# A change to a kernel

A Trainium2 kernel in raw Bass for eight cores. Each change is traced through the code before it is run; then its result is given, and at the end why.

## The inputs

From the reference program:

~~~python
D_MODEL = 1024
BATCH = 8
SEQ = 8192
DEPTH = 2
HEAD_DIM = 64
SWA_Q_HEADS = 8
SWA_KV_HEADS = 2
SWA_WINDOW = 128
FOX_HEADS = 8
BLOCK = 128
D_FF = 2816
CONV_WIDTH = 3
LN_EPS = 1e-5
NEG_INF = -1e30
FOX_GATE_BIAS_INIT = 3.0
DEEPNORM_ALPHA = (2 * DEPTH) ** 0.25
DEEPNORM_BETA = (8 * DEPTH) ** -0.25
SWA_Q = SWA_Q_HEADS * HEAD_DIM
SWA_KV = SWA_KV_HEADS * HEAD_DIM
FOX_W = FOX_HEADS * HEAD_DIM
SPLIT_SIZES = (SWA_Q, SWA_KV, SWA_KV, FOX_W, FOX_W, FOX_W, FOX_HEADS, D_MODEL, D_MODEL)
N_IN = SWA_Q + 2 * SWA_KV + 3 * FOX_W + FOX_HEADS + 2 * D_MODEL
kernel_name = "hybrid_swa_sink_fox_gated_convffn_deepnorm"
def setup_inputs(seed: int = 0) -> dict:
    key = jax.random.key(seed)
    ks = jax.random.split(key, 16)
    f32 = jnp.float32
    L = DEPTH
    beta = DEEPNORM_BETA
    x = jax.random.normal(ks[0], (BATCH, SEQ, D_MODEL), f32)
    ln_mix_g = 1.0 + 0.02 * jax.random.normal(ks[1], (L, D_MODEL), f32)
    ln_mix_b = 0.02 * jax.random.normal(ks[2], (L, D_MODEL), f32)
    col_scale = np.ones((N_IN,), np.float32)
    va0 = SWA_Q + SWA_KV
    col_scale[va0:va0 + SWA_KV] = beta
    vb0 = SWA_Q + 2 * SWA_KV + 2 * FOX_W
    col_scale[vb0:vb0 + FOX_W] = beta
    w_in = jax.random.normal(ks[3], (L, D_MODEL, N_IN), f32) * (D_MODEL ** -0.5) * jnp.asarray(col_scale)
    bias_off = np.zeros((N_IN,), np.float32)
    f0 = SWA_Q + 2 * SWA_KV + 3 * FOX_W
    bias_off[f0:f0 + FOX_HEADS] = FOX_GATE_BIAS_INIT
    b_in = 0.02 * jax.random.normal(ks[4], (L, N_IN), f32) + jnp.asarray(bias_off)
    attn_sinks = 0.5 * jax.random.normal(ks[5], (L, SWA_Q_HEADS), f32)
    w_proj_a = jax.random.normal(ks[6], (L, SWA_Q, D_MODEL), f32) * (SWA_Q ** -0.5) * beta
    w_proj_b = jax.random.normal(ks[7], (L, FOX_W, D_MODEL), f32) * (FOX_W ** -0.5) * beta
    w_out = jax.random.normal(ks[8], (L, D_MODEL, D_MODEL), f32) * (D_MODEL ** -0.5) * beta
    ln_ffn_g = 1.0 + 0.02 * jax.random.normal(ks[9], (L, D_MODEL), f32)
    ln_ffn_b = 0.02 * jax.random.normal(ks[10], (L, D_MODEL), f32)
    w_ffn_in = jax.random.normal(ks[11], (L, D_MODEL, 2 * D_FF), f32) * (D_MODEL ** -0.5) * beta
    conv_w = jax.random.normal(ks[12], (L, CONV_WIDTH, D_FF), f32) * (CONV_WIDTH ** -0.5)
    conv_b = 0.02 * jax.random.normal(ks[13], (L, D_FF), f32)
    w_ffn_out = jax.random.normal(ks[14], (L, D_FF, D_MODEL), f32) * (D_FF ** -0.5) * beta
    return {"x": x, "ln_mix_g": ln_mix_g, "ln_mix_b": ln_mix_b, "w_in": w_in, "b_in": b_in,
            "attn_sinks": attn_sinks, "w_proj_a": w_proj_a, "w_proj_b": w_proj_b, "w_out": w_out,
            "ln_ffn_g": ln_ffn_g, "ln_ffn_b": ln_ffn_b, "w_ffn_in": w_ffn_in, "conv_w": conv_w,
            "conv_b": conv_b, "w_ffn_out": w_ffn_out}
~~~

## The kernel

This version passes the check below. Parts that the changes do not touch are left out, as marked.

~~~python
from collections import deque
from contextlib import ExitStack
import numpy as np
import concourse.bass as bass
import concourse.mybir as mybir
from concourse.bass_utils import run_bass_kernel_spmd
F32 = mybir.dt.float32
BF16 = mybir.dt.bfloat16
AF = mybir.ActivationFunctionType
ALU = mybir.AluOpType
D = 1024
S = 8192
DEPTH = 2
TT = 512
KC = 8
DFF = 2816
FC = DFF // 128
ALPHA = float((2 * DEPTH) ** 0.25)
# ... lines 19 to 28 left out
class Eng:
# ... lines 30 to 33 left out
    def wait(self, *toks):
        for tok in toks:
            if tok is None:
                continue
            if isinstance(tok, list):
                self.wait(*tok)
                continue
            so, v = tok
            if self.waited.get(id(so), 0) >= v:
                continue
            self.waited[id(so)] = v
            self.e.wait_ge(so.sem, v)
    def sig(self, ins):
        self.s.cnt += 1
        ins.then_inc(self.s.sem, 1)
        return (self.s, self.s.cnt)
    def dma(self, out, in_, so, **kw):
        so.cnt += 16
        self.e.dma_start(out=out, in_=in_, **kw).then_inc(so.sem, 16)
        return (so, so.cnt)
class Ring:
    def __init__(self, bufs):
        self.bufs = bufs
        self.free = [None] * len(bufs)
        self.i = 0
    def get(self):
        idx = self.i % len(self.bufs)
        self.i += 1
        return idx, self.bufs[idx], self.free[idx]
def build_program():
    NT = S // TT
    NB = S // 128
    nc = bass.Bass("TRN2", target_bir_lowering=False)
    def din(name, shape, dt=F32):
        return nc.dram_tensor(name, list(shape), dt, kind="ExternalInput").ap()
    def dscr(name, shape, dt):
        return nc.dram_tensor(name, list(shape), dt, kind="Internal").ap()
    xf = din("xf", [NT, 128, KC, TT])
    w1f_in = din("w1f", [DEPTH, 128, 13, KC, 128])
# ... lines 73 to 79 stand in the diff
    b_g = din("b_g", [DEPTH, 128, 16])
    snk = din("snk", [DEPTH, 2, 1, 4])
    ln_in = din("ln", [DEPTH, 128, 4, KC])
    cw_in = din("cw", [DEPTH, 128, 3, FC])
# ... lines 84 to 88 left out
    outT = nc.dram_tensor("outT", [NT, 128, KC, TT], F32, kind="ExternalOutput").ap()
    HB = [dscr(f"HB{l}", [NT, 128, KC, TT], BF16) for l in range(DEPTH)]
    H2 = dscr("H2", [NT, 128, KC, TT], F32)
    W1F = dscr("W1F", [128, 13, KC, 128], BF16)
# ... lines 93 to 99 stand in the diff
    VBP = dscr("VBP", [4, 128, NB, 192], BF16)
    KP = dscr("KP", [8, 3, S], BF16)
    QP = dscr("QP", [8, 3, S], BF16)
    ED = dscr("ED", [8, S], F32)
    OAT = dscr("OAT", [NT, 128, 4, TT], BF16)
    PE = Eng(nc, nc.tensor, "pe")
    ACT = Eng(nc, nc.scalar, "act")
    DVE = Eng(nc, nc.vector, "dve")
    POOL = Eng(nc, nc.gpsimd, "pool")
    SP = Eng(nc, nc.sync, "sp")
# ... lines 110 to 115 left out
    def so(name):
        if name not in sems:
            sems[name] = SemObj(nc, name)
        return sems[name]
# ... lines 120 to 131 left out
    CR = T_("CR", [128, NT + 1, 8], F32)
    t0 = SP.dma(identf[:], c_ident, so("c0"))
# ... lines 134 to 140 stand in the diff
    nc.vector.memset(CR[:, 0, :], 0.0)
    t_const = DVE.sig(nc.vector.memset(tiny[:], 0.0))
    for E in ENGS:
        E.wait(t_const)
    def barrier(extra=()):
        toks = list(extra)
        toks.append(ACT.sig(act(out=tiny[0:1, 0:1], in_=tiny[0:1, 4:5], func=AF.Identity)))
        toks.append(DVE.sig(nc.vector.memset(tiny[0:1, 1:2], 0.0)))
        toks.append(POOL.sig(nc.gpsimd.memset(tiny[0:1, 2:3], 0.0)))
# ... lines 150 to 165 stand in the diff
            w1f = A("w1f", [128, 13, KC, 128], BF16)
            w1v = A("w1v", [128, KC, 648], BF16)
            bq = A("bq", [128, 13], F32)
            bv = A("bv", [128, 648], F32)
            hb = [A(f"hb{i}", [128, KC, TT], BF16) for i in range(2)]
# ... lines 171 to 191 left out
            banks = Ring([es.enter_context(nc.psum_tensor(uniq(f"pa{i}"), [128, 512], F32)) for i in range(2)])
            sps = es.enter_context(nc.psum_tensor(uniq("pas"), [128, 2, 1024], F32))
            ssl = Ring([sps[:, 0, :], sps[:, 1, :]])
            o0 = es.enter_context(nc.psum_tensor(uniq("pao0"), [128, 512], F32))
            o1 = es.enter_context(nc.psum_tensor(uniq("pao1"), [128, 512], F32))
# ... lines 197 to 216 stand in the diff
            SP.dma(skt[0:64, :], snk[l, 1].partition_broadcast(64), so_b)
# ... lines 218 to 220 left out
            ld_tok = [None, None]
# ... lines 222 to 234 stand in the diff
                    else:
                        wt[c] = SP.dma(w1v[:], W1V, so("w1b_13"))
# ... lines 237 to 250 left out
            o_free = [None, None]
            zt_free = [None]
            c_prev = [None]
            def proj(c, T):
                bi, bank, bfree = banks.get()
                PE.wait(bfree, wt[c], ld_tok[T % 2])
# ... lines 257 to 259 left out
            def stage_a(n, kcur, kprv, qt, t_q):
                b = n % 4
                out = []
                for which in ((0, 1) if n > 0 else (1,)):
# ... lines 264 to 277 left out
                    DVE.wait(t_s, afree)
# ... lines 279 to 281 left out
                    ACT.wait(t_a, pfree)
# ... lines 283 to 286 left out
            def stage_pv(n, parts, t_v):
                PE.wait(t_v, o_free[0], o_free[1])
# ... lines 289 to 295 left out
            def stage_n1(t_o):
                di, dn, dfree = denr.get()
                DVE.wait(t_o, dfree)
# ... lines 299 to 305 left out
                ACT.wait(t_l, rfree)
# ... lines 307 to 309 left out
            def stage_n2(n, ri, rt, t_r, oai, oat, oafree):
                b = n % 4
                qs = slice(b * 128, (b + 1) * 128)
                DVE.wait(t_r, oafree)
# ... lines 314 to 327 left out
            for T in range(NT):
# ... lines 329 to 336 left out
                ACT.wait(t_mm, kfree)
                t_q = ACT.sig(act(out=kt[:], in_=bank[:], func=AF.Identity, bias=bq[:, 4:5], scale=1.0))
                banks.free[bi] = t_q
                for c in range(4):
                    bi, bank, t_mm = proj(c, T)
                    ACT.wait(t_mm, qfree)
# ... lines 343 to 354 left out
                for b in range(4):
                    bi, bank, bfree = banks.get()
                    PE.wait(bfree, wt[13])
# ... lines 358 to 390 left out
                for b in range(4):
                    n = 4 * T + b
                    parts_n = stage_a(n, (kt, vt), kprv, qt, t_q)
                    for c2 in range(2):
# ... lines 395 to 397 left out
                        ACT.wait(t_mm, sbfree)
# ... lines 399 to 415 left out
                        if b == 0 and c2 == 1:
                            bi, bank, bfree = banks.get()
                            PE.wait(bfree, t_lf)
# ... lines 419 to 431 left out
                        if b == 1 and c2 == 1:
                            bi, bank, bfree = banks.get()
                            PE.wait(bfree, t_dt)
                            t_tr = PE.sig(mm(bank[0:32, 0:128], lhsT=dt_[:].rearrange("p b h -> p (b h)"), rhs=identf[:], start=True, stop=True))
                            hi, (kp, qp, r1, r2, ed), hfree = csr.get()
                            DVE.wait(t_tr, hfree)
                            t_1 = DVE.sig(nc.vector.tensor_copy(out=kp[:, 0, :], in_=bank[0:32, 0:128]))
                            DVE.wait(t_1)
                            t_2 = DVE.sig(nc.vector.tensor_tensor(out=r1[:], in0=bank[0:32, 0:128], in1=kp[:, 0, :], op=ALU.subtract))
                            DVE.wait(t_2)
                            t_3 = DVE.sig(nc.vector.tensor_copy(out=kp[:, 1, :], in_=r1[:]))
                            DVE.wait(t_3)
# ... lines 444 to 448 left out
                            ACT.wait(t_tr, t_2, hfree)
# ... lines 450 to 453 left out
                            for b2 in range(4):
                                ts = slice(T * TT + b2 * 128, T * TT + (b2 + 1) * 128)
                                ps = slice(b2 * 8, (b2 + 1) * 8)
                                SP.dma(KP[:, :, ts], kp[ps], so(f"pash{hi}"))
                                SP.dma(QP[:, :, ts], qp[ps], so(f"pash{hi}"))
                                tk = SP.dma(ED[:, ts], ed[ps], so(f"pash{hi}"))
# ... lines 460 to 465 stand in the diff
                kar.free[(ki + 2) % 3] = t_mm
                var.free[(vi + 2) % 3] = t_mm
            pn, parts, tv, oai_, oat_, oaf_ = pend_pv
            t_o = stage_pv(pn, parts, tv)
            stage_n2(pn, *stage_n1(t_o), oai_, oat_, oaf_)
            barrier(list(stores.values()))
    def phase_b(l):
        hres = xf if l == 0 else H2
        hdst = outT if l == DEPTH - 1 else H2
        with ExitStack() as es:
# ... lines 476 to 478 left out
            hb = A("hb", [128, KC, TT], BF16)
            oab = A("oab", [128, 4, TT], BF16)
            ob = [A(f"ob{i}", [128, 4, TT], BF16) for i in range(2)]
            mg = A("mg", [128, KC, TT], BF16)
            hb1 = A("hb1", [128, KC, TT], BF16)
            actb = A("actb", [128, FC, TT], BF16)
            gbr = Ring([A(f"gb{i}", [128, TT + 2], F32) for i in range(2)])
            tr = Ring([A(f"t{i}", [128, TT], F32) for i in range(3)])
            thr = Ring([A(f"th{i}", [128, TT], F32) for i in range(2)])
            sqr = Ring([A(f"sq{i}", [128, TT], F32) for i in range(2)])
            tmr = Ring([A(f"tm{i}", [128, TT], F32) for i in range(2)])
            acc_r = A("accr", [128, TT], F32)
# ... lines 491 to 498 stand in the diff
            lnp = A("lnp", [128, 4, KC], F32)
            cwt = A("cwt", [128, 3, FC], F32)
            cbt = A("cbt", [128, FC], F32)
# ... lines 502 to 504 left out
            pr = Ring([A(f"fp{i}", [128, 2, TT], BF16) for i in range(3)])
# ... lines 506 to 511 stand in the diff
            sps = es.enter_context(nc.psum_tensor(uniq("fS"), [128, 2, 2, 512], F32))
            ssl = Ring([sps[:, 0], sps[:, 1]])
            oA = es.enter_context(nc.psum_tensor(uniq("fOA"), [128, 512], F32))
            oB = es.enter_context(nc.psum_tensor(uniq("fOB"), [128, 512], F32))
            banks = Ring([es.enter_context(nc.psum_tensor(uniq(f"pb{i}"), [128, 512], F32)) for i in range(2)])
# ... lines 517 to 525 left out
            t_i = DVE.sig(nc.vector.memset(halo[1][:], 0.0))
            DVE.wait(t_b)
# ... lines 528 to 541 stand in the diff
            wnext = [0]
            wuse = [0]
# ... lines 544 to 550 stand in the diff
                    if any(wbusy[a:a + units]):
                        return
# ... lines 553 to 558 stand in the diff
                    wpos[0] = a + units
                    wnext[0] += 1
            def wget():
                i = wuse[0]
                wuse[0] += 1
                view, tk, a, units = winfo.pop(i)
                return view, tk, (a, units)
            def wdone(span, tok):
                a, units = span
                for u in range(a, a + units):
                    wfree[u] = tok
                    wbusy[u] = False
                wfetch()
# ... lines 572 to 582 left out
            pp_free = [None, None]
# ... lines 584 to 590 stand in the diff
            def load_chunk(i):
# ... lines 592 to 628 left out
            def fox_tile(T):
# ... lines 630 to 645 left out
                Q = qt[T % 2]
                s_out = {}
                def emit_s(ui):
# ... lines 649 to 675 left out
                    ACT.wait(t_s, pfree)
# ... lines 677 to 685 left out
                def emit_pv(ui):
# ... lines 687 to 693 left out
                    if first:
                        PE.wait(o_free[0], o_free[1])
                    PE.wait(t_p)
                    mm(oA[:, c0:TT], lhsT=vch[s][:, jj, 0:128], rhs=pb[:, 0, c0:TT], start=first, stop=fin)
                    t_o = PE.sig(mm(oB[:, c0:TT], lhsT=vch[s][:, jj, 64:192], rhs=pb[:, 1, c0:TT], start=first, stop=fin))
                    pr.free[pi] = t_o
                    if jj == CB - 1 or j == 4 * T + 3:
                        ch_free[s] = t_o
                        load_chunk(ci + 2)
                    if j == 4 * T - 1:
# ... lines 704 to 710 stand in the diff
                        e_free[0] = t_e
                        load_e(i + 1)
# ... lines 713 to 747 stand in the diff
                for ui in range(n + LOOK):
# ... lines 749 to 755 left out
                    if bgq:
                        bgq.popleft()()
                    yield cost
                while bgq:
                    bgq.popleft()()
# ... lines 761 to 767 stand in the diff
            oa_free = [None]
# ... lines 769 to 773 left out
            hb1_free = [None]
# ... lines 775 to 786 stand in the diff
                SP.wait(hb_free[0], oa_free[0])
                hb_tok[0] = SP.dma(hb[:], HB[l][T], so("pbhb"))
# ... lines 789 to 794 left out
            def stats_chunk(h, m, t_r):
                qi, sq, qfree = sqr.get()
                ACT.wait(t_r, qfree)
                t_q = ACT.sig(act(out=sq[:], in_=h[:, m, :], func=AF.Square))
                if m == 0:
                    DVE.wait(t_r, acc["pe"])
                    acc["ar"] = DVE.sig(nc.vector.tensor_copy(out=acc_r[:], in_=h[:, 0, :]))
                    POOL.wait(t_q, acc["pe"])
                    acc["aq"] = POOL.sig(nc.gpsimd.tensor_copy(out=acc_q[:], in_=sq[:]))
                else:
                    DVE.wait(t_r, acc["ar"])
                    acc["ar"] = DVE.sig(nc.vector.tensor_tensor(out=acc_r[:], in0=acc_r[:], in1=h[:, m, :], op=ALU.add))
# ... lines 807 to 813 stand in the diff
                b2, k2, f2 = banks.get()
                PE.wait(acc["aq"], f2)
                t_2 = PE.sig(mm(k2[:], lhsT=onesf[:], rhs=acc_q[:], start=True, stop=True))
                acc["pe"] = t_2
                DVE.wait(t_1)
                t_m = DVE.sig(nc.vector.tensor_scalar(out=mean_s[:], in0=k1[:], scalar1=1.0 / D, scalar2=None, op0=ALU.mult))
                banks.free[b1] = t_m
                DVE.wait(t_m)
                t_v = DVE.sig(nc.vector.tensor_tensor(out=var_s[:], in0=mean_s[:], in1=mean_s[:], op=ALU.mult))
                DVE.wait(t_v, t_2)
                t_v = DVE.sig(nc.vector.scalar_tensor_tensor(out=var_s[:], in0=k2[:], scalar=1.0 / D, in1=var_s[:], op0=ALU.mult, op1=ALU.subtract))
# ... lines 825 to 871 stand in the diff
                        if l < DEPTH - 1:
                            hi, hs, hfree = hst.get()
                            POOL.wait(t_o, hfree)
                            t_h = POOL.sig(nc.gpsimd.tensor_copy(out=hs[:], in_=h[:, m - 1, :]))
                            SP.wait(t_h)
                            hst.free[hi] = SP.dma(HB[l + 1][T, :, m - 1, :], hs[:], so(f"pbhs{hi}"))
                            stores[("hs", hi)] = hst.free[hi]
                            fr.append(t_h)
                        h_free[T % 2] = fr
# ... lines 881 to 887 stand in the diff
                return ins
            def gp(T):
                O = ob[T % 2]
                for m in range(KC):
                    view, wtok, span = wget()
                    PE.wait(wtok, hb_tok[0], oa_tok[0])
                    pair = []
                    for x in range(2):
# ... lines 896 to 902 stand in the diff
                        ACT.wait(t_g, hfree)
                        t_th = ACT.sig(act(out=th[:], in_=bank[:], func=AF.Tanh, bias=bg[:, 8 * x + m:8 * x + m + 1], scale=0.5))
                        banks.free[bi] = t_th
                        tick()
                        yield 4.0
                        bi, bank, bfree = banks.get()
                        src = oab if x == 0 else O
                        if x == 1 and m == 0:
                            PE.wait(ob_tok[T])
                        PE.wait(bfree)
                        t_y = PE.sig(group(view, 16 + 4 * x, src, 4, bank, 0, 4))
                        ti, tb, tfree = tr.get()
                        DVE.wait(t_y, t_th, tfree)
# ... lines 916 to 919 left out
                        tick()
                        yield 4.0
                    wdone(span, t_y)
# ... lines 923 to 928 stand in the diff
                load_hb(T + 1)
            def dense_iter(T):
                h = hbuf[T % 2]
                for m in range(KC):
                    view, wtok, span = wget()
# ... lines 934 to 940 stand in the diff
                    DVE.wait(t_mm, h_tok[T % 2])
# ... lines 942 to 991 stand in the diff
                    banks.free[bi] = t_ge
                    POOL.wait(gfree)
                    t_hl = POOL.sig(nc.gpsimd.tensor_copy(out=gb[:, 0:2], in_=hin[:, f, :]))
                    ti, tb, tfree = tr.get()
                    POOL.wait(t_ge, tfree)
# ... lines 997 to 1028 stand in the diff
                    wdone(span, t_mm)
                    DVE.wait(t_mm)
                    t_r = DVE.sig(nc.vector.scalar_tensor_tensor(out=h[:, m, :], in0=h[:, m, :], scalar=2.0 * ALPHA, in1=bank[:], op0=ALU.mult, op1=ALU.add))
                    banks.free[bi] = t_r
                    stats_chunk(h, m, t_r)
# ... lines 1034 to 1042 stand in the diff
                la = lb = True
                while la or lb:
# ... lines 1045 to 1059 left out
            for _ in fox_tile(0):
                pass
# ... lines 1062 to 1067 stand in the diff
                    for _ in dense_iter(T):
                        pass
            barrier(list(stores.values()))
# ... lines 1071 to 1090 left out
def host_layout(inputs):
    f = lambda a: np.ascontiguousarray(np.asarray(a, dtype=np.float32))
    w_in, b_in = f(inputs["w_in"]), f(inputs["b_in"])
    L = w_in.shape[0]
# ... lines 1095 to 1101 left out
    w1v = parts(w_in[:, :, vcols]).transpose(0, 2, 1, 3)
    blk = lambda w, nm: parts(w).reshape(L, -1, 128, nm, 128).transpose(0, 3, 2, 1, 4)
# ... lines 1104 to 1110 stand in the diff
        wfo=flat(blk(f(inputs["w_ffn_out"]), KC)),
        b_q=fm(b_in[:, fcols]), b_v=f(b_in[:, vcols].reshape(L, 1, 648)), b_g=fm(b_in[:, O_GA:O_GA + 2048]),
# ... lines 1113 to 1121 left out
    common.update(c_ident=ident, c_negm=negm, c_tri=tri, c_swam=swam)
# ... lines 1123 to 1130 left out
~~~

## The check

Each version is built for the chip and then run in the instruction-level simulator with its race detector on. The run must end, and the outputs must be finite and agree with the reference within bounds. A version can fail by a data race, a semaphore race, a deadlock, NaN or inf, wrong values, a read of memory that it has not written, or a refusal by the build. The simulator fills memory that was never written with NaN and refuses most reads of bytes that still belong to an earlier tile.

## Change 1, to the kernel above

~~~diff
--- before.py
+++ after.py
@@ -73,7 +73,7 @@
     w1v_in = din("w1v", [DEPTH, 128, KC, 648])
     wpost_in = din("wpost", [DEPTH, KC, 128, 24 * 128])
     wo_in = din("wo", [DEPTH, KC, 128, 8 * 128])
-    wf_in = din("wf", [DEPTH, FC, 128, 16 * 128])
+    wf_in = din("wf", [DEPTH, 2 * FC, 128, 8 * 128])
     wfo_in = din("wfo", [DEPTH, KC, 128, FC * 128])
     b_q = din("b_q", [DEPTH, 128, 13])
     b_v = din("b_v", [DEPTH, 1, 648])
@@ -93,7 +93,7 @@
     W1V = dscr("W1V", [128, KC, 648], BF16)
     WPOST = dscr("WPOST", [DEPTH, KC, 128, 24 * 128], BF16)
     WO = dscr("WO", [DEPTH, KC, 128, 8 * 128], BF16)
-    WF = dscr("WF", [DEPTH, FC, 128, 16 * 128], BF16)
+    WF = dscr("WF", [DEPTH, 2 * FC, 128, 8 * 128], BF16)
     WFO = dscr("WFO", [DEPTH, KC, 128, FC * 128], BF16)
     QBP = dscr("QBP", [NT, 128, 4, TT], BF16)
     KBP = dscr("KBP", [4, 128, S], BF16)
@@ -134,7 +134,7 @@
     t3 = SP.dma(trif[:], c_tri, so("c3"))
     t1 = POOL.dma(identb[:], c_ident, so("c1"))
     t2 = POOL.dma(negmb[:], c_negm, so("c2"))
-    xc = [POOL.dma(HB[0][0], xf[0], so("xc0"))]
+    xc = [None]
     DVE.wait(t0, t1, t2, t3)
     nc.vector.memset(onesf[:], 1.0)
     nc.vector.memset(eps_t[:], 4.0 * EPS)
@@ -150,16 +150,25 @@
         for E in ENGS:
             E.wait(*toks)
     cast_tok = {}
-    def cast_post(l):
+    def cast_jobs(l):
+        jobs = []
+        def job(dst, src, key):
+            def run():
+                cast_tok[key] = POOL.dma(dst, src, so(f"wc_{key[0]}{key[1]}"))
+            jobs.append(run)
+        if l > 0:
+            for c in range(13):
+                job(W1F[:, c], w1f_in[l, :, c], ("w1", l))
+            job(W1V, w1v_in[l], ("w1", l))
         for m in range(KC):
-            POOL.dma(WPOST[l, m], wpost_in[l, m], so(f"wc{l}"))
+            job(WPOST[l, m], wpost_in[l, m], ("po", l))
         for m in range(KC):
-            cast_tok[l] = POOL.dma(WO[l, m], wo_in[l, m], so(f"wc{l}"))
-    def cast_ffn(l):
-        for f in range(FC):
-            POOL.dma(WF[l, f], wf_in[l, f], so(f"wc{l}"))
+            job(WO[l, m], wo_in[l, m], ("wo", l))
+        for f in range(0, 2 * FC, 2):
+            job(WF[l, f:f + 2], wf_in[l, f:f + 2], ("wf", l))
         for m in range(KC):
-            cast_tok[l] = POOL.dma(WFO[l, m], wfo_in[l, m], so(f"wc{l}"))
+            job(WFO[l, m], wfo_in[l, m], ("wd", l))
+        return deque(jobs)
     def phase_a(l):
         with ExitStack() as es:
             A = lambda name, shape, dt: es.enter_context(nc.sbuf_tensor(uniq(name), shape, dt))
@@ -197,20 +206,16 @@
             wt = [None] * 14
             worder = [4, 0, 1, 2, 3, 13, 5, 6, 7, 8, 9, 10, 11, 12]
             if l == 0:
+                t_x0 = POOL.dma(hb[0][:], xf[0], so("xc0"))
                 for c in worder:
                     if c < 13:
                         wt[c] = POOL.dma(w1f[:, c], w1f_in[0, :, c], so(f"w1_{c}"))
                     else:
                         wt[c] = POOL.dma(w1v[:], w1v_in[0], so("w1_13"))
-                for T in range(1, NT):
-                    xc.append(POOL.dma(HB[0][T], xf[T], so(f"xc{T % 16}")))
-                cast_post(0)
-                cast_ffn(0)
-                for c in range(13):
-                    POOL.dma(W1F[:, c], w1f_in[1, :, c], so("wc_w1"))
-                cast_tok["w1"] = POOL.dma(W1V, w1v_in[1], so("wc_w1"))
-                cast_post(1)
-                cast_ffn(1)
+                jobs = cast_jobs(0)
+                per = -(-len(jobs) // max(1, NT - 2))
+                for T in (1, 2):
+                    xc.append(POOL.dma(HB[0][T], xf[T], so(f"xc{T % 4}")))
             so_b = so("pab")
             SP.dma(bq[:], b_q[l], so_b)
             SP.dma(mk[:], c_swam, so_b)
@@ -222,13 +227,16 @@
             hb_free = [None, None]
             def load(T):
                 p = T % 2
+                if l == 0 and T == 0:
+                    ld_tok[0] = t_x0
+                    return
                 SP.wait(hb_free[p])
                 if l == 0:
                     SP.wait(xc[T])
                 ld_tok[p] = SP.dma(hb[p][:], HB[l][T], ld_sem[p])
             load(0)
             if l > 0:
-                SP.wait(cast_tok["w1"])
+                SP.wait(cast_tok[("w1", l)])
                 for c in worder:
                     if c < 13:
                         wt[c] = SP.dma(w1f[:, c], W1F[:, c], so(f"w1b_{c}"))
@@ -460,6 +468,15 @@
                             csr.free[hi] = tk
                             stores[("sh", hi)] = tk
                     pend_pv = (n, parts_n, t_v, oai, oat, oafree)
+                if l == 0:
+                    POOL.wait(t_mm)
+                    if T == 0:
+                        POOL.dma(HB[0][0], xf[0], so("xc0"))
+                    if T + 3 < NT:
+                        xc.append(POOL.dma(HB[0][T + 3], xf[T + 3], so(f"xc{(T + 3) % 4}")))
+                    for _ in range(per):
+                        if jobs:
+                            jobs.popleft()()
                 hb_free[p] = t_mm
                 qar.free[qi] = t_mm
                 kprv = (kt, vt)
@@ -491,8 +508,8 @@
             acc_q = A("accq", [128, TT], F32)
             mean_s = A("mean", [128, TT], F32)
             var_s = A("vars", [128, TT], F32)
-            rstd_s = A("rstd", [128, TT], F32)
-            nmr_s = A("nmr", [128, TT], F32)
+            rstd_l = [A(f"rstd{i}", [128, TT], F32) for i in range(2)]
+            nmr_l = [A(f"nmr{i}", [128, TT], F32) for i in range(2)]
             hst = Ring([A(f"hst{i}", [128, TT], BF16) for i in range(2)])
             halo = [A(f"halo{i}", [128, FC, 2], F32) for i in range(2)]
             bg = A("bg", [128, 16], F32)
@@ -506,6 +523,7 @@
             er = [A(f"fe{i}", [128, TT], F32) for i in range(2)]
             ua = [A(f"fu{i}", [128, TT], F32) for i in range(2)]
             rec = A("frec", [128, TT], F32)
+            nu = A("fnu", [128, TT], F32)
             kaug = [A(f"fka{i}", [64, TT], BF16) for i in range(2)]
             qaug = [A(f"fqa{i}", [64, TT], BF16) for i in range(2)]
             btr = [A(f"fbt{i}", [128, NB, 8], F32) for i in range(2)]
@@ -528,14 +546,17 @@
             t_bg = DVE.sig(nc.vector.tensor_scalar(out=bg[:], in0=bg[:], scalar1=0.5, scalar2=None, op0=ALU.mult))
             ACT.wait(t_b, t_bg)
             POOL.wait(t_b, t_i)
-            SP.wait(t_i, cast_tok[l])
-            wseq = [(WPOST[l, m], 3, 24 * 128) for m in range(KC)]
+            SP.wait(t_i)
+            jobs = cast_jobs(l + 1) if l + 1 < DEPTH else deque()
+            per = -(-len(jobs) // max(1, NT - 1))
+            post = [(WPOST[l, m], 3, 24 * 128, "po") for m in range(KC)]
+            wseq = list(post)
             for T in range(NT):
-                wseq += [(WO[l, m], 1, 8 * 128) for m in range(KC)]
+                wseq += [(WO[l, m], 1, 8 * 128, "wo") for m in range(KC)]
                 if T + 1 < NT:
-                    wseq += [(WPOST[l, m], 3, 24 * 128) for m in range(KC)]
-                wseq += [(WF[l, f], 2, 16 * 128) for f in range(FC)]
-                wseq += [(WFO[l, m], 3, FC * 128) for m in range(KC)]
+                    wseq += post
+                wseq += [(WF[l, i], 1, 8 * 128, "wf") for i in range(2 * FC)]
+                wseq += [(WFO[l, m], 3, FC * 128, "wd") for m in range(KC)]
             wfree = [None] * NWU
             wbusy = [False] * NWU
             wpos = [0]
@@ -544,7 +565,7 @@
             winfo = {}
             def wfetch():
                 while wnext[0] < len(wseq):
-                    src, units, cols = wseq[wnext[0]]
+                    src, units, cols, key = wseq[wnext[0]]
                     a = wpos[0]
                     if a + units > NWU:
                         a = 0
@@ -553,6 +574,7 @@
                     for u in range(a, a + units):
                         SP.wait(wfree[u])
                         wbusy[u] = True
+                    SP.wait(cast_tok[(key, l)])
                     view = wring[:, a * WUNIT:a * WUNIT + cols]
                     tk = SP.dma(view, src, so(f"wr{wnext[0] % 16}"))
                     winfo[wnext[0]] = (view.rearrange("p (c n) -> p c n", n=128), tk, a, units)
@@ -584,7 +606,7 @@
             ob_tok = {}
             ob_free = [None, None]
             o_free = [None, None]
-            u_free = [None, None]
+            u_free = [None]
             rec_free = [None]
             bt_free = [None, None]
             bgq = deque()
@@ -704,7 +726,7 @@
                         while bgq:
                             bgq.popleft()()
                         i = 4 * T + p
-                        DVE.wait(t_o, u_free[0], u_free[1], e_tok[i])
+                        DVE.wait(t_o, u_free[0], e_tok[i])
                         nc.vector.tensor_tensor(out=ua[0][:], in0=oA[:], in1=er[0][:], op=ALU.mult)
                         t_e = DVE.sig(nc.vector.tensor_tensor(out=ua[1][:], in0=oB[:], in1=er[1][:], op=ALU.mult))
                         o_free[0] = o_free[1] = t_e
@@ -713,35 +735,34 @@
                     if j == 4 * T + 3:
                         while bgq:
                             bgq.popleft()()
-                        DVE.wait(t_o, u_free[0], u_free[1])
+                        DVE.wait(t_o, u_free[0], o_free[0], rec_free[0])
                         if T == 0:
-                            nc.vector.tensor_copy(out=ua[0][:], in_=oA[:])
-                            t_u = DVE.sig(nc.vector.tensor_copy(out=ua[1][:], in_=oB[:]))
+                            nc.vector.tensor_copy(out=nu[0:64, :], in_=oA[0:64, :])
+                            nc.vector.tensor_copy(out=rec[0:64, :], in_=oA[64:128, :])
+                            nc.vector.tensor_copy(out=nu[64:128, :], in_=oB[64:128, :])
+                            t_u = DVE.sig(nc.vector.tensor_copy(out=rec[64:128, :], in_=oB[0:64, :]))
                         else:
-                            DVE.wait(o_free[0])
-                            nc.vector.tensor_tensor(out=ua[0][:], in0=oA[:], in1=ua[0][:], op=ALU.add)
-                            t_u = DVE.sig(nc.vector.tensor_tensor(out=ua[1][:], in0=oB[:], in1=ua[1][:], op=ALU.add))
+                            nc.vector.tensor_tensor(out=nu[0:64, :], in0=oA[0:64, :], in1=ua[0][0:64, :], op=ALU.add)
+                            nc.vector.tensor_tensor(out=rec[0:64, :], in0=oA[64:128, :], in1=ua[0][64:128, :], op=ALU.add)
+                            nc.vector.tensor_tensor(out=nu[64:128, :], in0=oB[64:128, :], in1=ua[1][64:128, :], op=ALU.add)
+                            t_u = DVE.sig(nc.vector.tensor_tensor(out=rec[64:128, :], in0=oB[0:64, :], in1=ua[1][0:64, :], op=ALU.add))
+                            u_free[0] = t_u
                         o_free[0] = o_free[1] = t_u
                         norm(T, p, t_u)
                 def norm(T, p, t_u):
-                    st_ = {}
-                    def recip(x, q):
-                        cs = slice(q * 256, (q + 1) * 256)
-                        DVE.wait(t_u, rec_free[0])
-                        lo, hi = (64, 0) if x == 0 else (0, 64)
-                        st_[x] = DVE.sig(nc.vector.reciprocal(out=rec[hi:hi + 64, cs], in_=ua[x][lo:lo + 64, cs]))
-                    def fin_(x):
-                        hi = 0 if x == 0 else 64
-                        DVE.wait(st_[x], ob_free[T % 2])
-                        tk = DVE.sig(nc.vector.tensor_tensor(out=ob[T % 2][hi:hi + 64, p, :], in0=ua[x][hi:hi + 64, :], in1=rec[hi:hi + 64, :], op=ALU.mult))
-                        u_free[x] = tk
-                        if x == 1:
-                            rec_free[0] = tk
-                            ob_tok[T] = tk
-                    for x in range(2):
-                        for q in range(2):
-                            bgq.append(lambda x=x, q=q: recip(x, q))
-                        bgq.append(lambda x=x: fin_(x))
+                    st_ = [None]
+                    def recip(q):
+                        cs = slice(q * 128, (q + 1) * 128)
+                        DVE.wait(t_u)
+                        st_[0] = DVE.sig(nc.vector.reciprocal(out=rec[:, cs], in_=rec[:, cs]))
+                    def fin_():
+                        DVE.wait(st_[0], ob_free[T % 2])
+                        tk = DVE.sig(nc.vector.tensor_tensor(out=ob[T % 2][:, p, :], in0=nu[:], in1=rec[:], op=ALU.mult))
+                        rec_free[0] = tk
+                        ob_tok[T] = tk
+                    for q in range(4):
+                        bgq.append(lambda q=q: recip(q))
+                    bgq.append(fin_)
                 if T == 1:
                     load_e(4)
                 n = len(units)
@@ -761,7 +782,7 @@
                     yield 0.0
             def fox_cost(T):
                 return 4 * (4 * T * 3.0 + 4 * 4.0)
-            lnq = deque()
+            ln1q, ln2q = deque(), deque()
             hb_tok = [None]
             hb_free = [None]
             oa_tok = [None]
@@ -775,12 +796,13 @@
             act_tok = [None]
             act_free = [None]
             acc = {"ar": None, "aq": None, "pe": None}
-            rs = {"dve": None, "pool": None}
+            rs = [{"t": None, "dve": None, "pool": None} for _ in range(2)]
             stores = {}
-            def tick(n=1):
-                for _ in range(n):
-                    if lnq:
-                        lnq.popleft()()
+            def tick():
+                if ln2q:
+                    ln2q.popleft()()
+                elif ln1q:
+                    ln1q.popleft()()
             def load_hb(T):
                 if T >= NT:
                     return
@@ -807,7 +829,8 @@
                     POOL.wait(t_q, acc["aq"])
                     acc["aq"] = POOL.sig(nc.gpsimd.tensor_tensor(out=acc_q[:], in0=acc_q[:], in1=sq[:], op=ALU.add))
                 sqr.free[qi] = acc["aq"]
-            def ln_stats():
+            def ln_stats(q, i):
+                rstd_s, nmr_s = rstd_l[i], nmr_l[i]
                 b1, k1, f1 = banks.get()
                 PE.wait(acc["ar"], f1)
                 t_1 = PE.sig(mm(k1[:], lhsT=onesf[:], rhs=acc_r[:], start=True, stop=True))
@@ -825,47 +848,52 @@
                 banks.free[b2] = t_v
                 ACT.wait(t_v)
                 t_l = ACT.sig(act(out=var_s[:], in_=var_s[:], func=AF.Ln, bias=eps_t[:, 0:1], scale=1.0))
-                ACT.wait(t_l, rs["dve"])
+                ACT.wait(t_l, rs[i]["dve"])
                 t_r = ACT.sig(act(out=rstd_s[:], in_=var_s[:], func=AF.Exp, scale=-0.5))
                 def nmr():
-                    DVE.wait(t_r, rs["pool"])
-                    rs["t"] = DVE.sig(nc.vector.scalar_tensor_tensor(out=nmr_s[:], in0=mean_s[:], scalar=-1.0, in1=rstd_s[:], op0=ALU.mult, op1=ALU.mult))
-                    POOL.wait(rs["t"])
-                lnq.append(nmr)
-            def ln_pre(h, m, pst):
+                    DVE.wait(t_r, rs[i]["pool"])
+                    rs[i]["t"] = DVE.sig(nc.vector.scalar_tensor_tensor(out=nmr_s[:], in0=mean_s[:], scalar=-1.0, in1=rstd_s[:], op0=ALU.mult, op1=ALU.mult))
+                    POOL.wait(rs[i]["t"])
+                q.append(nmr)
+            def ln_pre(h, m, pst, i):
                 ti, tb, tfree = tmr.get()
-                DVE.wait(rs["t"], tfree)
-                t_a = DVE.sig(nc.vector.tensor_tensor(out=tb[:], in0=h[:, m, :], in1=rstd_s[:], op=ALU.mult))
-                rs["dve"] = t_a
+                DVE.wait(rs[i]["t"], tfree)
+                t_a = DVE.sig(nc.vector.tensor_tensor(out=tb[:], in0=h[:, m, :], in1=rstd_l[i][:], op=ALU.mult))
+                rs[i]["dve"] = t_a
                 POOL.wait(t_a)
-                t_t = POOL.sig(nc.gpsimd.tensor_tensor(out=tb[:], in0=tb[:], in1=nmr_s[:], op=ALU.add))
-                rs["pool"] = t_t
+                t_t = POOL.sig(nc.gpsimd.tensor_tensor(out=tb[:], in0=tb[:], in1=nmr_l[i][:], op=ALU.add))
+                rs[i]["pool"] = t_t
                 pst[m] = (ti, tb, t_t)
-            def ln_post(h, m, pst, gi):
+            def ln_post(h, m, pst, gi, T):
                 ti, tb, t_t = pst[m]
+                if T < NT // 2:
+                    ACT.wait(t_t)
+                    t_o = ACT.sig(act(out=h[:, m, :], in_=tb[:], func=AF.Identity, scale=lnp[:, gi, m:m + 1], bias=lnp[:, gi + 1, m:m + 1]))
+                    tmr.free[ti] = t_o
+                    return t_o
                 DVE.wait(t_t)
                 t_o = DVE.sig(nc.vector.tensor_scalar(out=h[:, m, :], in0=tb[:], scalar1=lnp[:, gi, m:m + 1], scalar2=lnp[:, gi + 1, m:m + 1],
                                                       op0=ALU.mult, op1=ALU.add))
                 tmr.free[ti] = t_o
                 return t_o
-            def queue_ln1(h):
+            def queue_ln1(h, T):
                 pst = {}
                 def step(m):
                     if m < KC:
-                        ln_pre(h, m, pst)
+                        ln_pre(h, m, pst, 0)
                     if m > 0:
-                        t_o = ln_post(h, m - 1, pst, 0)
+                        t_o = ln_post(h, m - 1, pst, 0, T)
                         POOL.wait(t_o, hb1_free[0])
                         hb1_tok[0] = POOL.sig(nc.gpsimd.tensor_copy(out=hb1[:, m - 1, :], in_=h[:, m - 1, :]))
                 for m in range(KC + 1):
-                    lnq.append(lambda m=m: step(m))
+                    ln1q.append(lambda m=m: step(m))
             def queue_ln2(h, T):
                 pst = {}
                 def step(m):
                     if m < KC:
-                        ln_pre(h, m, pst)
+                        ln_pre(h, m, pst, 1)
                     if m > 0:
-                        t_o = ln_post(h, m - 1, pst, 2)
+                        t_o = ln_post(h, m - 1, pst, 2, T)
                         SP.wait(t_o)
                         stores[("h", T % 2)] = tk = SP.dma(hdst[T, :, m - 1, :], h[:, m - 1, :], so(f"pbst{T % 2}"))
                         fr = [tk]
@@ -881,7 +909,7 @@
                         if m == KC:
                             load_h(T + 2)
                 for m in range(KC + 1):
-                    lnq.append(lambda m=m: step(m))
+                    ln2q.append(lambda m=m: step(m))
             def group(view, rows, rhs, n, bank, lo, hi):
                 for k in range(lo, hi):
                     ins = mm(bank[:], lhsT=view[:, rows + k, :], rhs=rhs[:, k, :], start=(k == 0), stop=(k == n - 1))
@@ -896,7 +924,6 @@
                         bi, bank, bfree = banks.get()
                         PE.wait(bfree)
                         group(view, 8 * x, hb, 8, bank, 0, 4)
-                        tick()
                         yield 4.0
                         t_g = PE.sig(group(view, 8 * x, hb, 8, bank, 4, 8))
                         hi, th, hfree = thr.get()
@@ -923,6 +950,10 @@
                     POOL.wait(t_m, mg_free[0])
                     mg_tok[0] = POOL.sig(nc.gpsimd.tensor_tensor(out=mg[:, m, :], in0=pair[0][1][:], in1=pair[1][1][:], op=ALU.add))
                     tr.free[pair[0][0]] = tr.free[pair[1][0]] = mg_tok[0]
+                    if m == 1 or m == 5:
+                        for _ in range(per // 2 + 1):
+                            if jobs:
+                                jobs.popleft()()
                 hb_free[0] = t_y
                 oa_free[0] = t_y
                 ob_free[T % 2] = t_y
@@ -934,7 +965,6 @@
                     bi, bank, bfree = banks.get()
                     PE.wait(wtok, bfree, mg_tok[0])
                     group(view, 0, mg, 8, bank, 0, 4)
-                    tick()
                     yield 4.0
                     t_mm = PE.sig(group(view, 0, mg, 8, bank, 4, 8))
                     wdone(span, t_mm)
@@ -942,50 +972,33 @@
                     t_r = DVE.sig(nc.vector.scalar_tensor_tensor(out=h[:, m, :], in0=h[:, m, :], scalar=2.0 * ALPHA, in1=bank[:], op0=ALU.mult, op1=ALU.add))
                     banks.free[bi] = t_r
                     if m == 0 and T > 0:
-                        ln_stats()
+                        ln_stats(ln2q, 1)
                         queue_ln2(hbuf[(T - 1) % 2], T - 1)
                     stats_chunk(h, m, t_r)
-                    tick()
                     yield 4.0
                 mg_free[0] = t_mm
-                while lnq:
-                    tick()
                 if T + 1 < NT:
+                    if T > 0:
+                        ln2q.popleft()()
                     g = gp(T + 1)
                     for _ in range(2):
                         yield next(g)
-                    ln_stats()
-                    queue_ln1(h)
+                    ln_stats(ln1q, 0)
+                    queue_ln1(h, T)
                     for c in g:
                         yield c
                 else:
-                    ln_stats()
-                    queue_ln1(h)
-                while lnq:
+                    while ln2q:
+                        tick()
+                    ln_stats(ln1q, 0)
+                    queue_ln1(h, T)
+                while ln1q or ln2q:
                     tick()
                 hin, hout = halo[T % 2], halo[(T + 1) % 2]
                 PE.wait(hb1_tok[0])
-                pend = [None]
-                def fin_():
-                    if pend[0] is None:
-                        return
-                    f, ti, tb, hi, th, t_th, bu, banku, t_u = pend[0]
-                    pend[0] = None
-                    DVE.wait(t_th)
-                    t_s = DVE.sig(nc.vector.scalar_tensor_tensor(out=tb[:], in0=th[:], scalar=1.0, in1=tb[:], op0=ALU.add, op1=ALU.mult))
-                    thr.free[hi] = t_s
-                    DVE.wait(t_s, t_u, act_free[0])
-                    act_tok[0] = DVE.sig(nc.vector.tensor_tensor(out=actb[:, f, :], in0=tb[:], in1=banku[:], op=ALU.mult))
-                    banks.free[bu] = act_tok[0]
-                    tr.free[ti] = act_tok[0]
-                for f in range(FC):
-                    view, wtok, span = wget()
-                    bi, bank, bfree = banks.get()
-                    PE.wait(wtok, bfree)
-                    group(view, 0, hb1, 8, bank, 0, 4)
-                    fin_()
-                    yield 4.0
-                    t_g = PE.sig(group(view, 0, hb1, 8, bank, 4, 8))
+                fs = {}
+                t_act = [None] * FC
+                def gate_out(f, bi, bank, t_g):
                     gi, gb, gfree = gbr.get()
                     ACT.wait(t_g, gfree)
                     t_ge = ACT.sig(act(out=gb[:, 2:TT + 2], in_=bank[:], func=AF.Identity))
@@ -997,32 +1010,71 @@
                     t_1 = POOL.sig(nc.gpsimd.tensor_scalar(out=tb[:], in0=gb[:, 2:TT + 2], scalar1=cwt[:, 2, f:f + 1], scalar2=cbt[:, f:f + 1],
                                                            op0=ALU.mult, op1=ALU.add))
                     t_ho = POOL.sig(nc.gpsimd.tensor_copy(out=hout[:, f, :], in_=gb[:, TT:TT + 2]))
-                    yield 4.0
-                    bu, banku, bfree = banks.get()
-                    PE.wait(bfree)
-                    group(view, 8, hb1, 8, banku, 0, 4)
-                    DVE.wait(t_1, t_hl, t_ge)
+                    fs[f] = dict(gi=gi, gb=gb, ti=ti, tb=tb, tap=[t_ge, t_hl, t_1], ho=t_ho)
+                def taps(f):
+                    z = fs[f]
+                    gb, tb = z["gb"], z["tb"]
+                    DVE.wait(z["tap"])
                     t_2 = DVE.sig(nc.vector.scalar_tensor_tensor(out=tb[:], in0=gb[:, 1:TT + 1], scalar=cwt[:, 1, f:f + 1], in1=tb[:], op0=ALU.mult, op1=ALU.add))
                     DVE.wait(t_2)
-                    t_3 = DVE.sig(nc.vector.scalar_tensor_tensor(out=tb[:], in0=gb[:, 0:TT], scalar=cwt[:, 0, f:f + 1], in1=tb[:], op0=ALU.mult, op1=ALU.add))
-                    gbr.free[gi] = [t_3, t_ho]
-                    yield 4.0
-                    t_u = PE.sig(group(view, 8, hb1, 8, banku, 4, 8))
-                    wdone(span, t_u)
+                    z["conv"] = DVE.sig(nc.vector.scalar_tensor_tensor(out=tb[:], in0=gb[:, 0:TT], scalar=cwt[:, 0, f:f + 1], in1=tb[:], op0=ALU.mult, op1=ALU.add))
+                    gbr.free[z["gi"]] = [z["conv"], z["ho"]]
+                def tanh_(f):
+                    z = fs[f]
                     hi, th, hfree = thr.get()
-                    ACT.wait(t_3, hfree)
-                    t_th = ACT.sig(act(out=th[:], in_=tb[:], func=AF.Tanh, scale=0.5))
-                    pend[0] = (f, ti, tb, hi, th, t_th, bu, banku, t_u)
-                    yield 4.0
+                    ACT.wait(z["conv"], hfree)
+                    z["hi"], z["th"] = hi, th
+                    z["tanh"] = ACT.sig(act(out=th[:], in_=z["tb"][:], func=AF.Tanh, scale=0.5))
+                def silu_(f):
+                    z = fs[f]
+                    DVE.wait(z["tanh"])
+                    z["silu"] = DVE.sig(nc.vector.scalar_tensor_tensor(out=z["tb"][:], in0=z["th"][:], scalar=1.0, in1=z["tb"][:], op0=ALU.add, op1=ALU.mult))
+                    thr.free[z["hi"]] = z["silu"]
+                def fin_(f):
+                    z = fs.pop(f)
+                    DVE.wait(z["silu"], z["t_u"], act_free[0])
+                    t_act[f] = DVE.sig(nc.vector.tensor_tensor(out=actb[:, f, :], in0=z["tb"][:], in1=z["banku"][:], op=ALU.mult))
+                    banks.free[z["bu"]] = t_act[f]
+                    tr.free[z["ti"]] = t_act[f]
+                for i in range(FC + 3):
+                    if i < FC:
+                        view, wtok, span = wget()
+                        bi, bank, bfree = banks.get()
+                        PE.wait(wtok, bfree)
+                        group(view, 0, hb1, 8, bank, 0, 4)
+                    if i >= 3:
+                        fin_(i - 3)
+                    if 1 <= i <= FC:
+                        taps(i - 1)
+                    if i < FC:
+                        yield 4.0
+                        t_g = PE.sig(group(view, 0, hb1, 8, bank, 4, 8))
+                        wdone(span, t_g)
+                        gate_out(i, bi, bank, t_g)
+                        yield 4.0
+                    if 2 <= i < FC + 2:
+                        z = fs[i - 2]
+                        view, wtok, span = wget()
+                        z["bu"], z["banku"], bfree = banks.get()
+                        PE.wait(wtok, bfree)
+                        group(view, 0, hb1, 8, z["banku"], 0, 4)
+                        silu_(i - 2)
+                        yield 4.0
+                        z["t_u"] = t_u = PE.sig(group(view, 0, hb1, 8, z["banku"], 4, 8))
+                        wdone(span, t_u)
+                    if 1 <= i <= FC:
+                        tanh_(i - 1)
+                    if 2 <= i < FC + 2:
+                        yield 4.0
                 hb1_free[0] = t_u
-                POOL.wait(t_ho)
-                fin_()
                 for m in range(KC):
                     view, wtok, span = wget()
                     bi, bank, bfree = banks.get()
-                    PE.wait(wtok, bfree, act_tok[0])
+                    PE.wait(wtok, bfree)
                     for lo in range(0, FC, 4):
-                        ins = group(view, 0, actb, FC, bank, lo, min(FC, lo + 4))
+                        hi = min(FC, lo + 4)
+                        PE.wait(t_act[hi - 1])
+                        ins = group(view, 0, actb, FC, bank, lo, hi)
                         if lo + 4 < FC:
                             yield 4.0
                     t_mm = PE.sig(ins)
@@ -1034,9 +1086,9 @@
                     yield 2.0
                 act_free[0] = t_mm
                 if T == NT - 1:
-                    ln_stats()
+                    ln_stats(ln2q, 1)
                     queue_ln2(h, T)
-                    while lnq:
+                    while ln2q:
                         tick()
             def merge(ga, ca, gb_, cb):
                 a = b = 0.0
@@ -1062,6 +1114,9 @@
             wfetch()
             merge(fox_tile(1), fox_cost(1), gp(0), 192.0)
             for T in range(NT):
+                if T == NT - 1:
+                    while jobs:
+                        jobs.popleft()()
                 if T + 2 < NT:
                     merge(fox_tile(T + 2), fox_cost(T + 2), dense_iter(T), 784.0)
                 else:
@@ -1104,7 +1159,9 @@
     wa = f(inputs["w_proj_a"])[:, qa_cols, :]
     wpost = np.concatenate([blk(w_in[:, :, O_GA:O_GA + D], KC), blk(w_in[:, :, O_GB:O_GB + D], KC), blk(wa, KC), blk(f(inputs["w_proj_b"]), KC)], axis=3)
     wffn = f(inputs["w_ffn_in"])
-    wf = np.concatenate([blk(wffn[:, :, :DFF], FC), blk(wffn[:, :, DFF:], FC)], axis=3)
+    wg, wu = blk(wffn[:, :, :DFF], FC), blk(wffn[:, :, DFF:], FC)
+    order = [w for i in range(FC + 2) for w in ([wg[:, i]] if i < FC else []) + ([wu[:, i - 2]] if i >= 2 else [])]
+    wf = np.stack(order, axis=1)
     flat = lambda w: np.ascontiguousarray(w.reshape(w.shape[0], w.shape[1], 128, -1))
     return dict(
         w1f=f(w1f), w1v=f(w1v), wpost=flat(wpost), wo=flat(blk(f(inputs["w_out"]), KC)), wf=flat(wf),
~~~

### Trace

**Step 1. Hunks in order.**
- `wf_in`/`WF`: from `[FC,128,2048]` to `[2*FC,128,1024]`.
- `xc = [None]`: `HB[0][0]` is no longer cast up front.
- `cast_jobs`: a deque of POOL DMAs with one semaphore per kind and layer.
- Phase A, l=0: xf[0] is cast straight into `hb[0]`. `xc` uses 4 semaphores, and jobs are issued at tile ends.
- `load(0)` returns `t_x0`; layer 1 waits on `cast_tok[("w1", l)]`.
- Phase B buffers: `rstd`, `nmr` doubled, `nu` added.
- `wseq` has one-unit WF entries and a per-kind wait in `wfetch`.
- Fox end: `ua` final add goes to `nu`/`rec`; whole-partition reciprocal.
- LN: two queues, `rs` per queue, fewer ticks, ScalarE `ln_post` for T < 8.
- FFN loop: three-stage skew of gate, taps/tanh, up/product.
- Down projection: waits on `t_act` per group of four.
- Host `wf` order.

**Step 2. `xc` semaphores.** NT=16. xc0 takes `t_x0` (16), the `HB[0][0]` cast (32), then xc[4] (48, issued at the end of T=1). Can the wait for 16 be met by the second DMA? The second is issued after `POOL.wait(t_mm)` of T=0, and that matmul follows PE's wait on `ld_tok[0]`. No. The wait for 48 needs all three in full, so two in flight do no harm. xc[5] on xc1 is issued after tile 2's matmul, which follows load(1) and its wait for 16. The index exists: load(T+1) needs an entry appended by the end of T-2, and entries 1 and 2 are appended up front. Phase B reads `HB[0][0]`: SP has waited 48 at load(4), which covers it. `hb[0]` is overwritten by load(2) after `SP.wait(hb_free[p])`. The f32-to-bf16 cast comes from POOL, the queue that the Trainium skill's DMA page requires for casts.

**Step 3. Are all weights cast before use?** Layer 0: 8+8+22+8 = 46 jobs, per = ceil(46/14) = 4, used up by T=11. Layer 1: 60 jobs; each `gp` issues 3 at m=1 and 3 at m=5, so ten calls finish them, and a drain stands at T=NT-1. Every `cast_tok` holds the total of its own semaphore, so a partial count cannot meet it. In layer 1 `per` is 0 and the deque is empty. `W1F` has no reader in layer 0.

**Step 4. Weight order.** Host: for i in 0..23, gate i if i<22, then up i-2 if i>=2. Kernel: i=0 gate 0; i=1 gate 1; i=2 gate 2, up 0; i=22 up 20; i=23 up 21. The sequences agree, 44 entries, and `view` has 8 rows for `group(view, 0, ...)`. One-unit entries raise the number in flight; `wr{n % 16}` would be shared if NWU exceeded 16. The line that sets NWU is left out; the printed lines do not decide this.

**Step 5. Fox end.** From the old code, denominators are oA rows 64:128 and oB rows 0:64; numerators are oA 0:64 and oB 64:128. The new copies put exactly these into `rec` and `nu`, and both buffers are filled over 128 partitions. Each add has one PSUM input and one SBUF input, so the one-PSUM-input rule is kept. `DVE.wait(t_o, u_free[0], o_free[0], rec_free[0])`: `o_free[0]` is `t_e`, the token of the `ua` writes; `rec_free[0]` follows the last read of `nu` and `rec`, and its job is emitted because `bgq` is drained just above. Four quarters of 128 columns make 512, each after `t_u`. `ua` is rewritten after `u_free[0] = t_u`.

**Step 6. Shared `mean_s`, `var_s` with two LN queues.** At tile 5, m=0, `ln_stats(ln2q, 1)` writes both. Ticks are gone from the m loop, so its `nmr` is first in `ln2q` when `ln2q.popleft()()` runs. It waits for `t_r`, closing ScalarE's read of `var_s`. Could `ln_stats(ln1q, 0)` overwrite `mean_s` while `nmr` reads it? The second `next(g)` passes the tick after the tanh; that runs `ln_pre`, whose `DVE.wait(rs[i]["t"], tfree)` closes it. No bank is held by `gp` at that yield, as `banks.free[bi] = t_th` came before. `rstd_l` and `nmr_l` are separate by i. At T=0 `ln2q` is empty and the pop is guarded; at T=15 it is drained first.

**Step 7. `tmr` and `h`.** `tick` empties `ln2q` before `ln1q`, so the two-slot ring is never interleaved. With the ScalarE post, `h` is written after `t_t`, behind the DVE read. The later DVE residual on `h` has no direct ACT wait: t_o, POOL copy, `PE.wait(hb1_tok[0])`, `t_mm`, `DVE.wait(t_mm)` form the chain, and it also covers POOL's read. For LN2, SP waits `t_o` before the store, and `load_h` comes at m==KC, before dense_iter(T+1) needs it. LN2 steps: ten items against 32 ticks in `gp`, with the final `while` as cover.

**Step 8. FFN rings, two PSUM banks.** Gets: gate0 A, gate1 B, gate2 A, up0 B, gate3 A, up1 B. gate3 waits for ACT of gate2. up1 takes B after `fin_(0)` at i=3 has set its free token. Tail: i=22 has no gate; up20 takes A (free from gate21), i=23 `fin_(20)`, up21 takes B (free from `t_act[19]`), i=24 `fin_(21)`. `tr` has three slots: tile 0's buffer is freed by `fin_(0)` at i=3, before `gate_out(3)` gets it. `gbr` has two: gate_out(2) follows taps(0). `thr` has two: tanh_(2) at i=3 follows silu_(0) at i=2. Each suffices.

**Step 9. Removed `POOL.wait(t_ho)`.** Next tile reads `halo` slots written by POOL. Is the read ordered? `gbr.free` carries `z["ho"]`; FC=22 is even, so gate_out(0) of the next tile waits for ho(20) and gate_out(1) for ho(21), through `POOL.wait(gfree)`. One counting semaphore makes ho(20) cover all earlier ones. Column 21 is read later still. Closed.

**Step 10. Down projection.** `PE.wait(t_act[hi - 1])` for hi = 4, 8, ..., 20, 22; DVE is strict FIFO, so each covers its four. `hb1_free[0] = t_u` is up 21, the last reader of hb1. `actb` rewrites wait for `act_free[0]`.

**Step 11. Deadlock and space.** Every printed wait names a token of an instruction emitted earlier, so emission order is a valid completion order; no cycle arises. SBUF grows by 3 × 2048 = 6144 bytes per partition in phase B; the total cannot be formed since `wring` and the chunk buffers are left out. Semaphores decrease on balance.

**Step 12. Weighing.** No printed line leads to a fault. The riskiest access is DVE's rewrite of `mean_s` for LN1 while LN2's `nmr` may still read it; `DVE.wait(rs[i]["t"], tfree)` in the tick before it closes it. What remains open is space and the size of the weight ring. The forecast is a pass.

Verdict before the run: it passes the check (chance of passing: 84 in 100).

### Result

The version passed the check. It also gave the right result on a Trainium2 chip.

## Why change 1 passed

A near version failed with a data race:

~~~text
RaceCondition: Single-core race (core 0)
WRITE(tm0_78) without proper synchronization with prior op WRITE(tm0_78) which is Pool instruction #219, but this WRITE is only synchronized with Pool instructions through #218.
Prior Instruction I-11155 :  PL TensorTensor out=[dt.float32@tm0_78_set:[[512, 128], [1, 512]]] in=[dt.float32@tm0_78_set:[[512, 128], [1, 512]], dt.float32@nmr1_87_set:[[512, 128], [1, 512]]] op=AluOpType.add  update:S[s_pool]++1
Current Instruction I-11214 : DVE TensorTensor out=[dt.float32@tm0_78_set:[[512, 128], [1, 512]]] in=[dt.float32@h1_61_set+512:[[4096, 128], [1, 512]], dt.float32@rstd0_84_set:[[512, 128], [1, 512]]] op=AluOpType.mult  update:S[s_dve]++1
~~~

From that version to this one:

~~~diff
--- before.py
+++ after.py
@@ -800,8 +800,8 @@
             stores = {}
             def tick():
-                if ln1q:
+                if ln2q:
+                    ln2q.popleft()()
+                elif ln1q:
                     ln1q.popleft()()
-                elif ln2q:
-                    ln2q.popleft()()
             def load_hb(T):
                 if T >= NT:
~~~

The two normalisations share the two-slot ring `tmr`. A slot taken in `ln_pre` gets its new free token only in `ln_post`, one queue step later. In `dense_iter(1)`, the second `next(g)` ticks once and runs LN2 step 0 for tile 0. It takes `tm0` (LN1 of tile 0 used eight slots), and its post is still queued when `queue_ln1` fills `ln1q`.

In this version `tick` pops `ln2q` first, so LN2 posts all its chunks before LN1 takes a slot. Its last step, `m == KC`, only posts and leaves no slot pending.

The near version popped `ln1q` first. LN1 step 0 took `tm1`. LN1 step 1 took `tm0` with a free token left from tile 0's LN1. The message names this pair: I-11155, a Pool add on `tm0` with `nmr1` (LN2), and I-11214, a DVE multiply of `h1` at offset 512 (chunk 1) with `rstd0` (LN1) into `tm0`. The rule comes from the code: a ring's free token must cover the slot's last user. The message shows the Pool wait one short, 218 against 219. The overwrite would also destroy the value that LN2's post still has to read.

The trace in hindsight. The forecast was right. None of the steps fails.

Step 7 decided it: "`tick` empties `ln2q` before `ln1q`, so the two-slot ring is never interleaved" is exactly what the near version breaks. Step 12 ranked `mean_s` as the riskiest access instead; that access is closed, but the near run shows that the `tmr` slot was the more fragile place.

Step 4 left the size of the weight ring open and step 11 the SBUF total, both on left-out lines. The pass settles that the version builds and that no fault showed there in the checked run; the chip run also gave right values.

To carry over. When two deferred queues share a buffer ring whose free token is set one step after the slot is taken, check that the pop order cannot start one queue while the other still holds a slot without its new token.
